# A change to a kernel

A Trainium2 kernel in raw Bass. Each change is traced through the code before it is run; then its result is given, and at the end why.

## The inputs

From the reference program:

~~~python
D_MODEL = 1024
BATCH = 1
SEQ = 1024
DEPTH = 1
DEC_BATCH = 8
DEC_SEQ = 8
PAST_LEN = 1024
PAGE_SIZE = 128
SB_HEADS = 8
SB_HEAD_DIM = 64
SB_WIDTH = SB_HEADS * SB_HEAD_DIM
SB_BLOCK = 128
SB_BIAS_INIT = -6.0
GLA_HEADS = 4
GLA_KEY_DIM = 64
GLA_VAL_DIM = 128
GLA_QK_WIDTH = GLA_HEADS * GLA_KEY_DIM
GLA_V_WIDTH = GLA_HEADS * GLA_VAL_DIM
GLA_GATE_RANK = 16
GLA_GATE_TEMP = 16.0
GLA_CHUNK = 16
MIX_WIDTH = SB_WIDTH + GLA_V_WIDTH
D_FF = 4 * D_MODEL
NORM_EPS = 1e-6
IN_SPLITS = (SB_WIDTH, SB_WIDTH, SB_WIDTH, GLA_QK_WIDTH, GLA_QK_WIDTH, GLA_V_WIDTH, GLA_V_WIDTH, GLA_GATE_RANK)
IN_WIDTH = 3 * SB_WIDTH + 2 * GLA_QK_WIDTH + 2 * GLA_V_WIDTH + GLA_GATE_RANK
kernel_name = "stickbreak_gla_hybrid_step"
_drawn_inputs = setup_inputs
def setup_inputs(seed: int = 0) -> dict:
    key = jax.random.key(seed)
    ks = jax.random.split(key, 24)
    n_pages = PAST_LEN // PAGE_SIZE
    n_used = DEC_BATCH * n_pages
    n_phys = n_used + max(1, n_used // 4)
    f32 = jnp.float32
    nrm = lambda k, s, sc: jax.random.normal(k, s, f32) * sc
    perm = jax.random.permutation(ks[7], n_phys)[:n_used].astype(jnp.int32)
    return {
        "x_prompt": nrm(ks[0], (BATCH, SEQ, D_MODEL), 1.0),
        "x_sample": nrm(ks[1], (DEC_BATCH, DEC_SEQ, D_MODEL), 1.0),
        "c_prompt": nrm(ks[2], (BATCH, D_MODEL), 1.0),
        "c_sample": nrm(ks[3], (DEC_BATCH, D_MODEL), 1.0),
        "cache_k": nrm(ks[4], (DEPTH, n_phys, PAGE_SIZE, SB_HEADS, SB_HEAD_DIM), 1.0),
        "cache_v": nrm(ks[5], (DEPTH, n_phys, PAGE_SIZE, SB_HEADS, SB_HEAD_DIM), 1.0),
        "state_gla": nrm(ks[6], (DEPTH, DEC_BATCH, GLA_HEADS, GLA_KEY_DIM, GLA_VAL_DIM), 0.3),
        "page_table": perm.reshape(DEC_BATCH, n_pages),
        "w_ada": nrm(ks[8], (DEPTH, D_MODEL, 6 * D_MODEL), 0.5 * D_MODEL ** -0.5),
        "b_ada": nrm(ks[9], (DEPTH, 6 * D_MODEL), 0.01),
        "g_mix": 1.0 + nrm(ks[10], (DEPTH, D_MODEL), 0.02),
        "w_in": nrm(ks[11], (DEPTH, D_MODEL, IN_WIDTH), D_MODEL ** -0.5),
        "b_sb": SB_BIAS_INIT + nrm(ks[20], (DEPTH, SB_HEADS), 0.5),
        "w_gla_gate": nrm(ks[12], (DEPTH, GLA_GATE_RANK, GLA_QK_WIDTH), GLA_GATE_RANK ** -0.5),
        "b_gla_gate": nrm(ks[13], (DEPTH, GLA_QK_WIDTH), 0.01),
        "g_gla_out": 1.0 + nrm(ks[14], (DEPTH, GLA_VAL_DIM), 0.02),
        "w_out": nrm(ks[15], (DEPTH, MIX_WIDTH, D_MODEL), MIX_WIDTH ** -0.5),
        "g_ffn": 1.0 + nrm(ks[16], (DEPTH, D_MODEL), 0.02),
        "w_up": nrm(ks[17], (DEPTH, D_MODEL, D_FF), D_MODEL ** -0.5),
        "w_down": nrm(ks[18], (DEPTH, D_FF, D_MODEL), D_FF ** -0.5),
        "g_final": 1.0 + nrm(ks[19], (D_MODEL,), 0.02),
    }
def setup_inputs(seed=0):
    import zlib
    import numpy as np
    out = dict(_drawn_inputs(seed))
    spreads = {}
    factors = {'cache_k': 3.261,
     'b_sb': 7.384,
     'b_gla_gate': 8.0,
     'g_gla_out': 26.539,
     'g_ffn': 6.151,
     'g_final': 7.956}
    for name, (base, spread) in spreads.items():
        noise = np.random.default_rng([zlib.crc32(name.encode()), seed]).standard_normal(out[name].shape)
        drawn = base * np.exp(spread * noise) if base else spread * noise
        out[name] = __import__('jax').numpy.asarray(drawn.astype(out[name].dtype))
    for name, factor in factors.items():
        out[name] = (out[name] * factor).astype(out[name].dtype)
    return out
~~~

## The kernel

This version passes the check below. Parts that the changes do not touch are left out, as marked.

~~~python
from contextlib import ExitStack, contextmanager
import concourse.bass as bass
from concourse import mybir
F32 = mybir.dt.float32
F32R = mybir.dt.float32r
BF16 = mybir.dt.bfloat16
ALU = mybir.AluOpType
ACT = mybir.ActivationFunctionType
P = 128
D = 1024
KD = D // P
TP = 1024
NSEQ, NEW = 8, 8
TS = NSEQ * NEW
T = TP + TS
NT = TP // P
PAGE = 128
NPAGE = 8
HEADS, HD = 8, 64
SB = HEADS * HD
GH, GK, GV = 4, 64, 128
RANK = 16
IN_W = 3 * SB + 2 * GH * GK + 2 * GH * GV + RANK
FF = 4096
# ... lines 25 to 28 left out
PANEL = 256
NMOD = 1 + NSEQ
CHUNKS = [(0, 384), (384, 384), (768, 320)]
# ... lines 32 to 34 left out
ROW_QG = 3 * SB
# ... lines 36 to 40 left out
VEC_B = 2 * KD + 3
SH1, SC1, GA1, SH2, SC2, GA2 = range(6)
class Program:
    def __init__(self, nc, io, ctx):
        self.nc, self.io, self.ctx = nc, io, ctx
        self.psum = ctx.enter_context(nc.psum_tensor("psum", [P, 8, 512], F32))
        self.bank = [self.psum[:, i, :] for i in range(8)]
        self.ident = self.sb("ident", [P, P])
        self.ident16 = self.sb("ident16", [P, P], BF16)
        self.causal16 = self.sb("causal16", [P, P], BF16)
        self.modT = self.sb("modT", [P, 6 * KD, NMOD])
        self.vecT = self.sb("vecT", [P, VEC_B + 6 * KD])
        self.cT = self.sb("cT", [P, KD, NMOD])
        self.mul1 = self.sb("mul1", [P, KD, NMOD])
        self.mul2 = self.sb("mul2", [P, KD, NMOD])
        self.sample_o = self.sb("sample_o", [P, 4, NSEQ, NEW])
        self.eps = self.sb("eps", [P, 1])
        self.projT = nc.dram_tensor("projT", [IN_W, T], F32, kind="Internal").ap()
        self.vgnat = nc.dram_tensor("vgnat", [T, GH * GV], F32, kind="Internal").ap()
    def sb(self, name, shape, dt=F32, ctx=None):
        return (ctx or self.ctx).enter_context(self.nc.sbuf_tensor(name, shape, dt))
    def sem(self, name):
        return self.nc.alloc_semaphore(name=name)
    @contextmanager
    def part(self):
        before = self.nc.snapshot_sems()
# ... lines 67 to 69 left out
    def mod(self, part, kc, row=0):
        return self.modT[:, part * KD + kc, row:row + 1]
# ... lines 72 to 79 left out
    def __init__(self, g, ctx, tag, buffers=None):
        self.raw = buffers.raw if buffers else [g.sb(f"{tag}_raw{i}", [P, KD, PANEL], ctx=ctx) for i in range(2)]
        self.hi = buffers.hi if buffers else [g.sb(f"{tag}_hi{i}", [P, KD, PANEL], F32R, ctx=ctx) for i in range(2)]
        self.lo = buffers.lo if buffers else [g.sb(f"{tag}_lo{i}", [P, KD, PANEL], F32R, ctx=ctx) for i in range(2)]
        self.loaded = [g.sem(f"{tag}_raw{i}_loaded") for i in range(2)]
        self.hi_done = g.sem(f"{tag}_hi_done")
        self.lo_done = g.sem(f"{tag}_lo_done")
# ... lines 87 to 96 left out
        last = pe.matmul(bank[0:NMOD, :], g.cT[:, k, :], w[:, k - k0, :], start=(k == 0), stop=(k == KD - 1))
# ... lines 98 to 100 left out
        last = pe.transpose(bank[:, c0 + m * NMOD:c0 + (m + 1) * NMOD], rows[:, m * P:(m + 1) * P], g.ident[0:NMOD, 0:NMOD])
    return last
def add_bias(dve, g, bank, c0, tile, n):
    bias = g.vecT[:, VEC_B + tile:VEC_B + tile + n].rearrange("p (m o) -> p m o", o=1).to_broadcast([P, n, NMOD])
# ... lines 105 to 110 left out
def stage_start(g, w_in):
# ... lines 112 to 114 left out
    xp = io["x_prompt"][0]
    xs = io["x_sample"].rearrange("s t d -> (s t) d")
    NCH = 2 * D // 512
    with ExitStack() as ctx:
        sb = lambda *a: g.sb(*a, ctx=ctx)
# ... lines 120 to 122 left out
        rows = [sb(f"ada_rows{i}", [NMOD, 512]) for i in range(2)]
        vec = sb("ada_vec", [VEC_B + 6 * KD, P])
        x = [sb(f"n1_x{i}", [P, D]) for i in range(9)]
        sq = sb("n1_sq", [P, D])
# ... lines 127 to 138 left out
        s_mm = g.sem("ada_chunk_summed")
# ... lines 140 to 142 left out
        s_x = [g.sem(f"n1_x{i}_loaded") for i in range(9)]
        s_ss = g.sem("n1_sumsq")
        s_ln = g.sem("n1_ln")
        s_rstd = g.sem("n1_rstd")
        s_xn = g.sem("n1_normed")
# ... lines 148 to 150 left out
        s_hi = g.sem("n1_hi")
        s_lo = g.sem("n1_lo")
        steps = [(gi, t0, n, k) for gi, (t0, n) in enumerate(GROUPS) for k in range(KD)]
        NB, NPR = 4, 2 * KD
# ... lines 155 to 280 left out
                def turn(j):
                    gi, t0, n, k = steps[j]
                    pe.wait_ge(s_xn, t0 + n)
                    if j >= NB:
                        pe.wait_ge(s_lo, j - NB + 1)
                    for i in range(n):
                        m = P if n > 1 else TS
                        last = pe.transpose(g.bank[j % NB][:, i * P:i * P + m], x[t0 + i][0:m, k * P:(k + 1) * P],
                                            g.ident[0:m, 0:m])
                    last.then_inc(s_tr, 1)
# ... lines 291 to 299 left out
def three_products(pe, out, w_hi, w_lo, x_hi, x_lo, k, nk):
    pe.matmul(out, w_hi, x_hi, start=(k == 0), stop=False)
    pe.matmul(out, w_hi, x_lo, start=False, stop=False)
    return pe.matmul(out, w_lo, x_hi, start=False, stop=(k == nk - 1))
# ... lines 304 to 306 left out
    NP = ROW_QG // PANEL
# ... lines 308 to 310 left out
        s_mm = g.sem("in_group_summed")
# ... lines 312 to 326 left out
                def low(i, s):
                    pool.wait_ge(w.hi_done, i + 1)
                    pool.tensor_tensor(w.lo[s][:], w.raw[s][:], w.hi[s][:], ALU.subtract).then_inc(w.lo_done, 1)
# ... lines 330 to 397 left out
                def round_hi(s, n, cols):
                    act.wait_ge(w.loaded[s], n * 16 + 16)
                    act.wait_ge(s_mm, n * 12 + s * 6 + 6)
                    act.copy(w.hi[s][:, :, cols], w.raw[s][:, :, cols]).then_inc(w.hi_done, 1)
# ... lines 402 to 416 left out
    def __init__(self, g, ctx):
        sb = lambda *a: g.sb(*a, ctx=ctx)
        self.g = g
        self.q = [sb(f"pa_q{i}", [P, TP]) for i in range(2)]
        self.k = [sb(f"pa_k{i}", [P, TP]) for i in range(2)]
        self.b = sb("pa_bias", [P, HEADS])
        self.b_hi = sb("pa_bias_hi", [P, HEADS], F32R)
        self.bias = sb("pa_bias_rows", [P, HEADS, P], F32R)
        self.ones = sb("pa_ones", [P, 512], F32R)
        self.made = sb("pa_tri_made", [P, P])
        self.tri = sb("pa_negtri", [P, P], F32R)
        self.pick = sb("pa_pick", [P, 2, P], F32R)
        self.spread = sb("pa_spread", [P, 2, P], F32R)
        self.later = [sb(f"pa_later{i}", [P, 512], F32R) for i in range(2)]
        self.loaded = [g.sem(f"pa_qk{i}_loaded") for i in range(2)]
        self.scaled = g.sem("pa_q_scaled")
        self.s_b = g.sem("pa_bias_loaded")
        self.s_bd = g.sem("pa_bias_rows_done")
        self.s_c = g.sem("pa_constants")
# ... lines 436 to 543 left out
def stage_project_gla_and_sample_attention(g):
# ... lines 545 to 547 left out
    PER = NTILE // (NSEQ // 2)
# ... lines 549 to 551 left out
    with ExitStack() as ctx:
        sb = lambda *a: g.sb(*a, ctx=ctx)
# ... lines 554 to 556 left out
        raw = [sb(f"pg_raw{i}", [P, KD, P]) for i in range(PER)]
# ... lines 558 to 586 left out
        s_hi = g.sem("pg_hi_done")
        s_lo = g.sem("pg_lo_done")
        s_mm = g.sem("pg_chunk_summed")
        s_ev = g.sem("pg_chunk_evacuated")
# ... lines 591 to 601 left out
        s_x = g.sem("sa_sums_subtracted")
# ... lines 603 to 613 left out
        O, ZN = g.bank[6], g.bank[7]
# ... lines 615 to 674 left out
                def low(n, m):
                    pool.wait_ge(s_hi, PER * n + m + 1)
                    pool.tensor_tensor(wlo[m][:], raw[m][:], whi[m][:], ALU.subtract).then_inc(s_lo, 1)
# ... lines 678 to 830 left out
                def high(n, m):
                    i = PER * n + m
                    act.wait_ge(s_raw[m], n * 16 + 16)
                    at_least(act, s_mm, 3 * (i - PER) + 3)
                    act.copy(whi[m][:], raw[m][:]).then_inc(s_hi, 1)
# ... lines 836 to 935 left out
def stage_prompt_attention(g, ops):
# ... lines 937 to 943 left out
    NZ, NA, NS, NW = 3, 3, 3, 3
    HALF = slice(0, HD), slice(HD, P)
# ... lines 946 to 953 left out
    def halves(u):
# ... lines 955 to 963 left out
    with ExitStack() as ctx:
        sb = lambda *a: g.sb(*a, ctx=ctx)
# ... lines 966 to 973 left out
        s_ln = g.sem("pa_ln")
# ... lines 975 to 985 left out
        C, O = g.bank[6], g.bank[7]
# ... lines 987 to 992 left out
        with g.nc.Block() as block:
# ... lines 994 to 1003 left out
            def _(pe):
                def score(u):
                    p, c, j = block_of(u)
                    n, x = width(u), left(c, j)
                    keys, cols = slice(j * P, (j + 1) * P), slice(c * 512 + x, (c + 1) * 512)
# ... lines 1009 to 1015 left out
                    for h in range(2):
                        done = pe.matmul(g.bank[2 * (u % NZ) + h][:, 0:n], ops.bias[HALF[h], 2 * p + h, :], ops.ones[HALF[h], 0:n],
# ... lines 1018 to 1024 left out
                def subtract_later(u):
                    p, c, j = block_of(u)
                    n = width(u)
                    for h in range(2):
# ... lines 1029 to 1031 left out
                        done = pe.matmul(out[:, 0:n], ops.tri[:], sl[:, u % NS, h, 0:n], start=False, stop=first(u),
                                         skip_group_check=True)
                        if not first(u):
                            x = left(c, j + 1)
                            pe.wait_ge(s_e, carries_before(u))
                            done = pe.matmul(out[:, x - left(c, j):n], ops.spread[:, h, :], later[(carries_before(u) - 1) % 2][:, x:512],
                                             start=False, stop=True, skip_group_check=True)
                        done.then_inc(s_y, 1)
                def carry(u):
# ... lines 1041 to 1045 left out
                    for h in range(2):
                        pe.matmul(C[:, x:512], ops.pick[:, h, :], sh[:, u % NS, h, 0:n], start=(first(u) and h == 0), stop=False,
                                  skip_group_check=True)
                        done = pe.matmul(C[:, x:512], ops.pick[:, h, :], sl[:, u % NS, h, 0:n], start=False, stop=True,
                                         skip_group_check=True)
                    done.then_inc(s_cs, 1)
                def multiply(u):
# ... lines 1053 to 1057 left out
                    for h in range(2):
                        head = (2 * p + h) * HD
                        done = pe.matmul(O[HALF[h], x:512], g.vnat[:, j, head:head + HD], w[:, u % NW, h, 0:n], start=first(u),
# ... lines 1061 to 1104 left out
            def _(dve):
# ... lines 1106 to 1118 left out
                def carry_lo(u):
# ... lines 1120 to 1122 left out
                    rows = HALF[1]
# ... lines 1124 to 1126 left out
                def output(u):
                    p, c, j = block_of(u)
                    cols = slice(c * 512, (c + 1) * 512)
# ... lines 1130 to 1143 left out
def stage_gla(g):
# ... lines 1145 to 1148 left out
    HALF = slice(0, GK), slice(GK, P)
    with ExitStack() as ctx:
        sb = lambda *a: g.sb(*a, ctx=ctx)
# ... lines 1152 to 1173 left out
        sq = sb("gl_sq", [P, GH, GV])
# ... lines 1175 to 1214 left out
        s_sq = g.sem("gl_squares")
# ... lines 1216 to 1230 left out
        s_x = g.sem("gl_sample_dve")
# ... lines 1232 to 1236 left out
        with nc.Block() as block:
# ... lines 1238 to 1317 left out
            def _(act):
                act.wait_ge(s_nb, 1)
                n = 0
                for m in range(2):
                    for c, (t0, tw) in enumerate(CHUNKS):
                        act.wait_ge(s_gate, 3 * m + c + 1)
                        act.activation(nx[:, m, t0:t0 + tw], g.bank[3 * m + c][:, 0:tw], ACT.Identity, scale=-1.0,
                                       bias=negb[:, m:m + 1]).then_inc(s_a, 1)
# ... lines 1326 to 1347 left out
                def copy_kn(i):
                    rows = P if i < NT else TS
# ... lines 1350 to 1353 left out
                def norms(i):
                    rows = P if i < NT else TS
# ... lines 1356 to 1395 left out
            def _(dve):
# ... lines 1397 to 1466 left out
                def scores(i):
                    rows = P if i < NT else TS
# ... lines 1469 to 1477 left out
                def normed(i):
                    rows = P if i < NT else TS
                    dve.wait_ge(s_rs, i + 1)
                    if i >= 2:
                        dve.wait_ge(s_ot, i - 1)
                    dve.tensor_tensor(on[i % 2][0:rows], OB[i % 2][0:rows].rearrange("t (h v) -> t h v", h=GH),
                                      rs[0:rows, i].rearrange("t (h o) -> t h o", o=1).to_broadcast([rows, GH, GV]),
                                      ALU.mult).then_inc(s_on, 1)
# ... lines 1486 to 1547 left out
            def _(pe):
# ... lines 1549 to 1553 left out
                def turn_keys(i):
                    rows = P if i < NT else TS
# ... lines 1556 to 1576 left out
                def output(i):
                    rows = P if i < NT else TS
# ... lines 1579 to 1607 left out
                def turn_out(i):
                    rows = P if i < NT else TS
# ... lines 1610 to 1641 left out
                        turn_out(i - 1)
                    if i + 2 < NADA:
                        ada(i + 2)
                turn_out(NT)
                pe.wait_ge(s_fin, N9)
                for s in range(NSEQ):
                    pe.wait_ge(s_km, s + 1)
                    for m in range(2):
# ... lines 1650 to 1671 stand in the diff
        s_xc = g.sem("out_x_copied")
        s_mm = g.sem("out_group_summed")
        s_ev = g.sem("out_added")
# ... lines 1675 to 1776 stand in the diff
                        dve.wait_ge(s_tm, kc + 1)
                        dve.tensor_tensor(g.x1T[:, kc, TP:T], g.x1T[:, kc, TP:T], t[:], ALU.add)
# ... lines 1779 to 1866 stand in the diff
    NG = FF // FB
    KF = FB // P
    NUP, NDN = 3 * KF, 3 * KD
    NGR = NUP + NDN
    NBANK = 6
    with ExitStack() as ctx:
        a_hi = g.sb("mlp_a_hi", [P, KF, T], F32R, ctx=ctx)
        a_lo = g.sb("mlp_a_lo", [P, KF, T], F32R, ctx=ctx)
# ... lines 1875 to 1880 stand in the diff
        s_ah = g.sem("mlp_a_hi_done")
        s_al = g.sem("mlp_a_lo_done")
        s_dn = g.sem("mlp_added")
        s_tm = g.sem("mlp_sample_scaled")
# ... lines 1885 to 1891 stand in the diff
            @block.sync
            def _(sp):
                def load(n, block_, p):
                    s = p % 2
                    sp.wait_ge(w.lo_done, n * 4 + (p - 1 if p >= 2 else p + 3))
                    if p < 2:
                        w.load(sp, w_up, bass.ds(block_ * FB + p * PANEL, PANEL), s)
                    else:
                        src = w_down[bass.ds(block_ * FB, FB), (p - 2) * 512:(p - 1) * 512].rearrange("(k p) c -> p k c", p=P)
                        sp.dma_start(down_view(w.raw[s]), src).then_inc(w.loaded[s], 16)
                with sp.Fori(0, NG - 1) as n:
# ... lines 1903 to 1906 left out
                load(NG - 1, NG - 1, 2)
                load(NG - 1, NG - 1, 3)
            def blocks(eng, split, work):
# ... lines 1910 to 1916 left out
                with eng.Fori(0, NG - 1) as n:
                    block_(n, True)
                block_(NG - 1, False)
            @block.gpsimd
            def _(pool):
                def split(n, p):
                    s = p % 2
                    pool.wait_ge(w.hi_done, n * 4 + p + 1)
                    pool.tensor_tensor(w.lo[s][:], w.raw[s][:], w.hi[s][:], ALU.subtract).then_inc(w.lo_done, 1)
                def work(n, p):
                    if p < 2:
                        for i, m, c in up_groups(p):
                            t0, tw = CHUNKS[c]
# ... lines 1930 to 1935 stand in the diff
                act.sem_inc(s_al, 3)
                def split(n, p):
                    s = p % 2
                    act.wait_ge(w.loaded[s], (n * 2 + p // 2) * 16 + 16)
                    act.wait_ge(s_mm, n * NGR + (NGR + slot_free(p)))
                    act.copy(w.hi[s][:], w.raw[s][:]).then_inc(w.hi_done, 1)
                def work(n, p):
                    if p < 2:
                        def hi(i, m, c):
                            t0, tw = CHUNKS[c]
# ... lines 1946 to 1951 stand in the diff
                            act.wait_ge(s_al, n * NUP + i + 1)
                            act.activation(r[i % 3][:, 0:tw], g.bank[i % NBANK][:, 0:tw], ACT.Relu).then_inc(s_re, 1)
                            if before:
# ... lines 1955 to 1968 stand in the diff
                        kc, c = divmod(i, 3)
                        t0, tw = CHUNKS[c]
                        pw = min(tw, TP - t0)
                        b = g.bank[(NUP + i) % NBANK]
                        dve.wait_ge(s_mm, NGR + n * NGR + NUP + i + 1)
                        dve.wait_ge(s_dn, n * NDN + i + 1)
                        if c == 2:
                            t = tmp[kc % 2]
                            dve.tensor_tensor(by_seq(t[:]), by_seq(b[:, pw:tw]), seq_row(g.modT[:, GA2 * KD + kc, 1:NMOD]),
                                              ALU.mult).then_inc(s_tm, 1)
                            dve.wait_ge(s_tm, n * KD + kc + 3)
                            dve.tensor_tensor(g.x1T[:, kc, TP:T], g.x1T[:, kc, TP:T], t[:], ALU.add)
                        out = g.x1T[:, kc, t0:t0 + pw]
                        dve.scalar_tensor_tensor(out=out, in0=b[:, 0:pw], scalar=g.mod(GA2, kc), in1=out, op0=ALU.mult,
                                                 op1=ALU.add).then_inc(s_dn, 1)
            @block.tensor
            def _(pe):
                pe.sem_inc(s_mm, NGR)
                with pe.Fori(0, NG) as n:
                    def bank_free(i):
                        p = i - NBANK
                        if p < 0:
                            pe.wait_ge(s_dn, n * NDN + NDN + p + 1)
                        elif p < NUP:
                            pe.wait_ge(s_re, n * NUP + p + 1)
                        else:
                            pe.wait_ge(s_dn, n * NDN + NDN + p - NUP + 1)
                    for u in range(2):
                        pe.wait_ge(w.lo_done, n * 4 + u + 1)
# ... lines 1998 to 2003 stand in the diff
                                                      h_hi[:, k, t0:t0 + tw], h_lo[:, k, t0:t0 + tw], k, KD)
                            last.then_inc(s_mm, 1)
                    for d in range(2):
                        pe.wait_ge(w.lo_done, n * 4 + d + 3)
                        hi, lo = down_view(w.hi[d]), down_view(w.lo[d])
                        for j in range(NDN // 2):
                            m, c = divmod(j, 3)
                            i = NUP + d * NDN // 2 + j
                            t0, tw = CHUNKS[c]
                            bank_free(i)
# ... lines 2014 to 2020 stand in the diff
def stage_final(g):
    nc, io = g.nc, g.io
    N9 = NT + 1
    yp = io["y_prompt"][0]
    ys = io["y_sample"].rearrange("s t d -> (s t) d")
    with ExitStack() as ctx:
        sb = lambda *a: g.sb(*a, ctx=ctx)
        gain = sb("fin_gain", [P, D])
        sq = [sb(f"fin_sq{i}", [P, D]) for i in range(2)]
        ss = sb("fin_ss", [P, N9, 2])
        rs = sb("fin_rstd", [P, N9])
        y = [sb(f"fin_y{i}", [P, D]) for i in range(3)]
        s_g = g.sem("fin_gain_loaded")
        s_tr = g.sem("fin_turned")
        s_sq = g.sem("fin_squared")
        s_su = g.sem("fin_summed")
        s_ln = g.sem("fin_ln")
# ... lines 2038 to 2040 left out
        with nc.Block() as block:
            @block.sync
            def _(sp):
                sp.dma_start(gain[:], io["g_final"].rearrange("(o d) -> o d", o=1).to_broadcast([P, D])).then_inc(s_g, 16)
# ... lines 2045 to 2062 left out
            def _(act):
                for i in range(N9):
                    w = P if i < NT else TS
                    for half in range(2):
# ... lines 2067 to 2069 left out
                        act.activation(sq[i % 2][0:w, half * 512:half * 512 + 512], g.bank[(2 * i + half) % 8][0:w], ACT.Square,
                                       accum_out=ss[0:w, i, half:half + 1]).then_inc(s_sq, 1)
                    act.wait_ge(s_su, i + 1)
                    act.activation(rs[0:w, i:i + 1], rs[0:w, i:i + 1], ACT.Ln, scale=1.0 / D, bias=g.eps[0:w]).then_inc(s_ln, 1)
                    act.wait_ge(s_ln, i + 1)
                    act.activation(rs[0:w, i:i + 1], rs[0:w, i:i + 1], ACT.Exp, scale=-0.5).then_inc(s_rs, 1)
            @block.vector
            def _(dve):
                dve.wait_ge(s_g, 16)
                for i in range(N9):
                    w = P if i < NT else TS
                    dve.wait_ge(s_sq, 2 * i + 2)
                    dve.tensor_tensor(rs[0:w, i:i + 1], ss[0:w, i, 0:1], ss[0:w, i, 1:2], ALU.add).then_inc(s_su, 1)
# ... lines 2083 to 2085 left out
                    for half in range(2):
                        cols = slice(half * 512, half * 512 + 512)
                        dve.scalar_tensor_tensor(out=y[i % 3][0:w, cols], in0=g.bank[(2 * i + half) % 8][0:w], scalar=rs[0:w, i:i + 1],
                                                 in1=gain[0:w, cols], op0=ALU.mult, op1=ALU.mult).then_inc(s_y, 1)
def build(nc, io):
    with ExitStack() as ctx:
        g = Program(nc, io, ctx)
        g.op_hi = g.sb("op_hi", [P, KD, T], F32R)
        g.op_lo = g.sb("op_lo", [P, KD, T], F32R)
        with ExitStack() as c:
            w_in = Panels(g, c, "in")
            stage_start(g, w_in)
            stage_project_in(g, w_in, g.op_hi, g.op_lo)
        with g.part():
            stage_project_gla_and_sample_attention(g)
        with ExitStack() as c:
            g.vnat = g.sb("vnat", [P, NT + 1, SB], ctx=c)
            with g.part():
                ops = PairOperands(g, c)
                stage_natural(g, ops)
                stage_prompt_attention(g, ops)
        stage_gla(g)
        g.x1T = g.sb("x1T", [P, KD, T])
# ... lines 2109 to 2116 stand in the diff
        ("state_prompt", (1, 1, GH, GK, GV)),
        ("k_sample", (1, NSEQ, NEW, HEADS, HD)), ("v_sample", (1, NSEQ, NEW, HEADS, HD)),
        ("state_sample", (1, NSEQ, GH, GK, GV))]
INS = ["x_prompt", "x_sample", "c_prompt", "c_sample", "cache_k", "cache_v", "state_gla", "page_table", "w_ada", "b_ada",
       "g_mix", "w_in", "b_sb", "w_gla_gate", "b_gla_gate", "g_gla_out", "w_out", "g_ffn", "w_up", "w_down", "g_final"]
def kernel(**inputs):
    import numpy as np
    from concourse import bacc
# ... lines 2125 to 2127 left out
    for name in INS:
        a = np.ascontiguousarray(inputs[name])
        arrays[f"in_{name}"] = a
        io[name] = nc.dram_tensor(f"in_{name}", a.shape, mybir.dt.from_np(a.dtype), kind="ExternalInput").ap()
    for name, shape in OUTS:
        io[name] = nc.dram_tensor(name, shape, F32, kind="ExternalOutput").ap()
# ... lines 2134 to 2136 left out
~~~

## The check

Each version is built for the chip and then run in the instruction-level simulator with its race detector on. The run must end, and the outputs must be finite and agree with the reference within bounds. A version can fail by a data race, a semaphore race, a deadlock, NaN or inf, wrong values, a read of memory that it has not written, or a refusal by the build. The simulator fills memory that was never written with NaN and refuses most reads of bytes that still belong to an earlier tile.

## Change 1, to the kernel above

~~~diff
--- before.py
+++ after.py
@@ -1650,22 +1650,101 @@
                         last = pe.matmul(g.bank[s][:, 2 * m * GV:(2 * m + 2) * GV], kem[s % 2][:, m * P:(m + 1) * P],
                                          v[NT % 3][0:TS, 2 * m * GV:(2 * m + 2) * GV], start=True, stop=True)
                     last.then_inc(s_xp, 1)
-def stage_project_out_and_norm(g, w, w_mlp):
+class SecondNorm:
+    def __init__(self, g, ctx):
+        self.g = g
+        self.rb = g.sb("n2_rstd", [P, T], ctx=ctx)
+        self.s_rb = g.sem("n2_rstd_done")
+        self.s_ln = g.sem("n2_ln")
+        self.s_xn = g.sem("n2_normed")
+        self.s_hi = g.sem("n2_hi")
+        self.s_md = g.sem("n2_modulated")
+        self.s_lop = g.sem("n2_pool_lo")
+        self.s_lod = g.sem("n2_dve_lo")
+        self.s_sn = g.sem("n2_sample_steps")
+    def buffers(self, xn, mod):
+        self.xn, self.mod = xn, mod
+    def piece(self, j):
+        c, k = divmod(j, KD)
+        t0, tw = CHUNKS[c]
+        return k, slice(t0, min(t0 + tw, TP)), min(tw, TP - t0)
+    def rstd(self, act, c, bank):
+        t0, tw = CHUNKS[c]
+        act.activation(self.rb[:, t0:t0 + tw], bank[:, 0:tw], ACT.Ln, scale=1.0 / D, bias=self.g.eps[:]).then_inc(self.s_ln, 1)
+        act.wait_ge(self.s_ln, c + 1)
+        act.activation(self.rb[:, t0:t0 + tw], self.rb[:, t0:t0 + tw], ACT.Exp, scale=-0.5).then_inc(self.s_rb, 1)
+    def normed(self, dve, j):
+        g = self.g
+        k, cols, w = self.piece(j)
+        dve.wait_ge(self.s_rb, j // KD + 1)
+        if j >= 4:
+            if j % 2:
+                dve.wait_ge(self.s_lod, j // 2 - 1)
+            else:
+                dve.wait_ge(self.s_md, j // 2 - 1)
+        if j % 2:
+            dve.scalar_tensor_tensor(out=self.xn[j % 4][:, 0:w], in0=g.x1T[:, k, cols], scalar=g.mul2[:, k, 0:1],
+                                     in1=self.rb[:, cols], op0=ALU.mult, op1=ALU.mult).then_inc(self.s_xn, 1)
+        else:
+            dve.tensor_tensor(self.xn[j % 4][:, 0:w], g.x1T[:, k, cols], self.rb[:, cols], ALU.mult).then_inc(self.s_xn, 1)
+    def high(self, act, j):
+        g = self.g
+        k, cols, w = self.piece(j)
+        act.wait_ge(self.s_xn, j + 1)
+        if j % 2:
+            act.activation(g.op_hi[:, k, cols], self.xn[j % 4][:, 0:w], ACT.Identity, bias=g.mod(SH2, k)).then_inc(self.s_hi, 1)
+            return
+        if j >= 4:
+            act.wait_ge(self.s_lop, j // 2 - 1)
+        for out, done in ((g.op_hi[:, k, cols], self.s_hi), (self.mod[j // 2 % 2][:, 0:w], self.s_md)):
+            act.activation(out, self.xn[j % 4][:, 0:w], ACT.Identity, scale=g.mul2[:, k, 0:1], bias=g.mod(SH2, k)).then_inc(done, 1)
+    def low_dve(self, dve, j):
+        g = self.g
+        k, cols, w = self.piece(j)
+        dve.wait_ge(self.s_hi, j + 1)
+        dve.scalar_tensor_tensor(out=g.op_lo[:, k, cols], in0=self.xn[j % 4][:, 0:w], scalar=g.mod(SH2, k),
+                                 in1=g.op_hi[:, k, cols], op0=ALU.add, op1=ALU.subtract).then_inc(self.s_lod, 1)
+    def low_pool(self, pool, j):
+        g = self.g
+        k, cols, w = self.piece(j)
+        pool.wait_ge(self.s_md, j // 2 + 1)
+        pool.tensor_tensor(g.op_lo[:, k, cols], self.mod[j // 2 % 2][:, 0:w], g.op_hi[:, k, cols], ALU.subtract).then_inc(self.s_lop, 1)
+    def samples(self, dve, xsn):
+        g = self.g
+        rows = lambda a: a.rearrange("p k (s o) -> p k s o", o=1).to_broadcast([P, KD, NSEQ, NEW])
+        seqs = xsn.rearrange("p k (s t) -> p k s t", s=NSEQ)
+        hi, lo = g.op_hi[:, :, TP:T], g.op_lo[:, :, TP:T]
+        rstd = self.rb[:, TP:T].rearrange("p (o t) -> p o t", o=1).to_broadcast([P, KD, TS])
+        dve.wait_ge(self.s_rb, 3)
+        dve.tensor_tensor(xsn, g.x1T[:, :, TP:T], rstd, ALU.mult).then_inc(self.s_sn, 1)
+        dve.wait_ge(self.s_sn, 1)
+        dve.tensor_tensor(seqs, seqs, rows(g.mul2[:, :, 1:NMOD]), ALU.mult).then_inc(self.s_sn, 1)
+        dve.wait_ge(self.s_sn, 2)
+        dve.tensor_tensor(seqs, seqs, rows(g.modT[:, SH2 * KD:(SH2 + 1) * KD, 1:NMOD]), ALU.add).then_inc(self.s_sn, 1)
+        dve.wait_ge(self.s_sn, 3)
+        dve.tensor_copy(hi, xsn).then_inc(self.s_sn, 1)
+        dve.wait_ge(self.s_sn, 4)
+        dve.tensor_tensor(lo, xsn, hi, ALU.subtract).then_inc(self.s_sn, 1)
+    def wait_chunk(self, pe, c):
+        pe.wait_ge(self.s_lop, 4 * c + 4)
+        pe.wait_ge(self.s_lod, 4 * c + 4)
+        if c == 2:
+            pe.wait_ge(self.s_sn, 5)
+def stage_project_out_and_norm(g, w, w_mlp, n2):
     nc, io = g.nc, g.io
     w_out = io["w_out"][0]
     xp = io["x_prompt"][0]
     xs = io["x_sample"].rearrange("s t d -> (s t) d")
+    NC = len(CHUNKS)
     NP = D // PANEL
-    WIN = [(0, 512), (512, 512)]
+    NL = NC * NP
     with ExitStack() as ctx:
         x = [g.sb(f"out_x{i}", [P, D], ctx=ctx) for i in range(9)]
         tmp = [g.sb(f"out_tmp{i}", [P, TS], ctx=ctx) for i in range(2)]
         sq = [g.sb(f"out_sq{i}", [P, CHUNKS[0][1]], ctx=ctx) for i in range(2)]
         ones = g.sb("out_ones", [P, P], ctx=ctx)
-        rb = g.sb("out_rstd", [P, T], ctx=ctx)
-        xn = [x[i][:, 0:512] for i in range(4)]
-        mod = [x[4 + i][:, 0:512] for i in range(3)]
-        xsn = x[7][:, 0:512].rearrange("p (k t) -> p k t", k=KD)
+        halves = [x[i][:, h * 512:h * 512 + 384] for i in range(3) for h in range(2)]
+        n2.buffers(halves[0:4], halves[4:6])
         s_x = [g.sem(f"out_x{i}_loaded") for i in range(9)]
         s_c = g.sem("out_ones_set")
         s_xt = g.sem("out_x_transposed")
@@ -1675,102 +1754,88 @@
         s_tm = g.sem("out_sample_scaled")
         s_sq = g.sem("out_squared")
         s_ss = g.sem("out_squares_summed")
-        s_ln = g.sem("n2_ln")
-        s_rb = g.sem("n2_rstd_done")
-        s_xn = g.sem("n2_normed")
-        s_md = g.sem("n2_modulated")
-        s_hi = g.sem("n2_hi")
-        s_lop = g.sem("n2_pool_lo")
-        s_lod = g.sem("n2_dve_lo")
-        s_sn = g.sem("n2_sample_steps")
-        turns = [None] + [(k, t0) for k in range(KD) for t0 in (0, 4)]
-        groups = [(k, c) for k in range(KD) for c in range(3)]
-        pieces = [(k, t0, tw) for t0, tw in WIN for k in range(KD)]
+        groups = [(c, k) for c in range(NC) for k in range(KD)]
+        NG = len(groups)
+        def normed_at(j):
+            return [] if j < 10 or j >= NG or not 2 <= j % KD < 6 else [j - KD - 2 + j % KD - 2, j - KD - 2 + j % KD - 1]
         with nc.Block() as block:
             @block.sync
             def _(sp):
-                def panel(p):
-                    sp.dma_start(w.raw[p % 2][:], w_out[:, p * PANEL:(p + 1) * PANEL].rearrange("(k p) c -> p k c", p=P)).then_inc(w.loaded[p % 2], 16)
+                def panel(l):
+                    p = l % NP
+                    sp.dma_start(w.raw[l % 2][:], w_out[:, p * PANEL:(p + 1) * PANEL].rearrange("(k p) c -> p k c", p=P)).then_inc(w.loaded[l % 2], 16)
                 panel(0)
-                sp.dma_start(x[8][0:TS], xs).then_inc(s_x[8], 16)
-                for i in range(8):
+                for i in range(3):
                     sp.dma_start(x[i][:], xp[i * P:(i + 1) * P]).then_inc(s_x[i], 16)
                 panel(1)
-                for p in range(2, NP):
-                    sp.wait_ge(w.lo_done, p - 1)
-                    panel(p)
+                for i in range(3, 8):
+                    sp.dma_start(x[i][:], xp[i * P:(i + 1) * P]).then_inc(s_x[i], 16)
+                sp.dma_start(x[8][0:TS], xs).then_inc(s_x[8], 16)
+                for l in range(2, NL):
+                    sp.wait_ge(w.lo_done, l - 1)
+                    panel(l)
                 for p in range(2):
-                    sp.wait_ge(w.lo_done, NP - 1 + p)
+                    sp.wait_ge(w.lo_done, NL - 1 + p)
                     w_mlp.load(sp, io["w_up"][0], slice(p * PANEL, (p + 1) * PANEL), p)
             @block.gpsimd
             def _(pool):
+                def lo(l):
+                    pool.wait_ge(w.hi_done, l + 1)
+                    pool.tensor_tensor(w.lo[l % 2][:], w.raw[l % 2][:], w.hi[l % 2][:], ALU.subtract).then_inc(w.lo_done, 1)
                 pool.memset(ones[:], 1.0).then_inc(s_c, 1)
-                for p in range(NP):
-                    pool.wait_ge(w.hi_done, p + 1)
-                    pool.tensor_tensor(w.lo[p % 2][:], w.raw[p % 2][:], w.hi[p % 2][:], ALU.subtract).then_inc(w.lo_done, 1)
+                for l in range(2):
+                    lo(l)
+                for j in range(NG):
+                    for piece in normed_at(j):
+                        if piece % 2 == 0:
+                            n2.low_pool(pool, piece)
+                    if j % 2 and j // 2 + 2 < NL:
+                        lo(j // 2 + 2)
                 w_mlp.first_lo(pool)
-                for j, (k, t0, tw) in enumerate(pieces):
-                    if j % 2 == 0:
-                        pool.wait_ge(s_md, j // 2 + 1)
-                        pool.tensor_tensor(g.op_lo[:, k, t0:t0 + tw], mod[j // 2 % 3], g.op_hi[:, k, t0:t0 + tw], ALU.subtract).then_inc(s_lop, 1)
             @block.scalar
             def _(act):
-                def round_hi(p):
-                    act.wait_ge(w.loaded[p % 2], 16 * (p // 2 + 1))
-                    if p >= 2:
-                        act.wait_ge(s_mm, 6 * (p - 1))
-                    act.copy(w.hi[p % 2][:], w.raw[p % 2][:]).then_inc(w.hi_done, 1)
+                def round_hi(l):
+                    act.wait_ge(w.loaded[l % 2], 16 * (l // 2 + 1))
+                    if l >= 2:
+                        act.wait_ge(s_mm, 2 * (l - 1))
+                    act.copy(w.hi[l % 2][:], w.raw[l % 2][:]).then_inc(w.hi_done, 1)
                 def copy_turn(j):
+                    c, k = groups[j]
+                    t0, tw = CHUNKS[c]
                     act.wait_ge(s_xt, j + 1)
-                    b = g.bank[3 + j % 2]
-                    if j == 0:
-                        act.copy(g.x1T[:, :, TP:T], b[:].rearrange("p (k t) -> p k t", k=KD)).then_inc(s_xc, 1)
-                    else:
-                        k, t0 = turns[j]
-                        act.copy(g.x1T[:, k, t0 * P:(t0 + 4) * P], b[:]).then_inc(s_xc, 1)
+                    act.copy(g.x1T[:, k, t0:t0 + tw], g.bank[3 + j % 2][:, 0:tw]).then_inc(s_xc, 1)
                 round_hi(0)
-                for j in range(5):
+                for j in range(2):
                     copy_turn(j)
                 round_hi(1)
-                for k in range(KD):
-                    for c, (t0, tw) in enumerate(CHUNKS):
-                        j = 3 * k + c
-                        act.wait_ge(s_ev, j + 1)
-                        if j >= 2:
-                            act.wait_ge(s_ss, j - 1)
-                        act.activation(sq[j % 2][:, 0:tw], g.x1T[:, k, t0:t0 + tw], ACT.Square).then_inc(s_sq, 1)
-                    if k + 2 < KD:
-                        copy_turn(2 * k + 5)
-                        copy_turn(2 * k + 6)
-                    if k % 2 and k // 2 + 2 < NP:
-                        round_hi(k // 2 + 2)
-                    if k == KD - 2:
-                        act.wait_ge(s_mm, 6 * (NP - 1))
+                for j, (c, k) in enumerate(groups):
+                    t0, tw = CHUNKS[c]
+                    if j % 2 and j // 2 + 2 < NL:
+                        round_hi(j // 2 + 2)
+                    if j == NG - 3:
+                        act.wait_ge(s_mm, NG - 2)
                         w_mlp.first_hi(act)
-                for c, (t0, tw) in enumerate(CHUNKS):
-                    act.wait_ge(s_ss, 3 * (KD - 1) + c + 1)
-                    act.activation(rb[:, t0:t0 + tw], g.bank[5 + c][:, 0:tw], ACT.Ln, scale=1.0 / D, bias=g.eps[:]).then_inc(s_ln, 1)
-                for c, (t0, tw) in enumerate(CHUNKS):
-                    act.wait_ge(s_ln, c + 1)
-                    act.activation(rb[:, t0:t0 + tw], rb[:, t0:t0 + tw], ACT.Exp, scale=-0.5).then_inc(s_rb, 1)
-                for j, (k, t0, tw) in enumerate(pieces):
-                    act.wait_ge(s_xn, j + 1)
-                    if j % 2:
-                        act.activation(g.op_hi[:, k, t0:t0 + tw], xn[j % 4], ACT.Identity, bias=g.mod(SH2, k)).then_inc(s_hi, 1)
-                        continue
-                    if j >= 6:
-                        act.wait_ge(s_lop, j // 2 - 2)
-                    for out, done in ((g.op_hi[:, k, t0:t0 + tw], s_hi), (mod[j // 2 % 3], s_md)):
-                        act.activation(out, xn[j % 4], ACT.Identity, scale=g.mul2[:, k, 0:1], bias=g.mod(SH2, k)).then_inc(done, 1)
+                    act.wait_ge(s_ev, j + 1)
+                    if j >= 2:
+                        act.wait_ge(s_ss, j - 1)
+                    act.activation(sq[j % 2][:, 0:tw], g.x1T[:, k, t0:t0 + tw], ACT.Square).then_inc(s_sq, 1)
+                    if j + 2 < NG:
+                        copy_turn(j + 2)
+                    if j > KD and k == 1:
+                        act.wait_ge(s_ss, j - 1)
+                        n2.rstd(act, c - 1, g.bank[4 + c])
+                    for piece in normed_at(j):
+                        n2.high(act, piece)
+                act.wait_ge(s_ss, NG)
+                n2.rstd(act, NC - 1, g.bank[4 + NC])
             @block.vector
             def _(dve):
-                for j, (kc, c) in enumerate(groups):
+                for j, (c, kc) in enumerate(groups):
                     t0, tw = CHUNKS[c]
                     pw = min(tw, TP - t0)
-                    b = g.bank[c]
+                    b = g.bank[j % 3]
                     dve.wait_ge(s_mm, j + 1)
-                    if c < 2:
-                        dve.wait_ge(s_xc, 2 * kc + 2 + c)
+                    dve.wait_ge(s_xc, j + 1)
                     if c == 2:
                         t = tmp[kc % 2]
                         dve.tensor_tensor(by_seq(t[:]), by_seq(b[:, pw:tw]), seq_row(g.modT[:, GA1 * KD + kc, 1:NMOD]), ALU.mult).then_inc(s_tm, 1)
@@ -1779,88 +1844,50 @@
                     out = g.x1T[:, kc, t0:t0 + pw]
                     dve.scalar_tensor_tensor(out=out, in0=b[:, 0:pw], scalar=g.mod(GA1, kc), in1=out, op0=ALU.mult,
                                              op1=ALU.add).then_inc(s_ev, 1)
-                def low(j):
-                    k, t0, tw = pieces[j]
-                    dve.wait_ge(s_hi, j + 1)
-                    dve.scalar_tensor_tensor(out=g.op_lo[:, k, t0:t0 + tw], in0=xn[j % 4], scalar=g.mod(SH2, k),
-                                             in1=g.op_hi[:, k, t0:t0 + tw], op0=ALU.add, op1=ALU.subtract).then_inc(s_lod, 1)
-                for j, (k, t0, tw) in enumerate(pieces):
-                    if j % KD == 0:
-                        dve.wait_ge(s_rb, 3 if t0 else 2)
-                    if j >= 4:
-                        if j % 2:
-                            dve.wait_ge(s_lod, j // 2 - 1)
-                        else:
-                            dve.wait_ge(s_md, j // 2 - 1)
-                    if j % 2:
-                        dve.scalar_tensor_tensor(out=xn[j % 4], in0=g.x1T[:, k, t0:t0 + tw], scalar=g.mul2[:, k, 0:1],
-                                                 in1=rb[:, t0:t0 + tw], op0=ALU.mult, op1=ALU.mult).then_inc(s_xn, 1)
-                    else:
-                        dve.tensor_tensor(xn[j % 4], g.x1T[:, k, t0:t0 + tw], rb[:, t0:t0 + tw], ALU.mult).then_inc(s_xn, 1)
-                    if j >= 3 and j % 2:
-                        low(j - 2)
-                low(len(pieces) - 1)
-                rows = lambda a: a.rearrange("p k (s o) -> p k s o", o=1).to_broadcast([P, KD, NSEQ, NEW])
-                seqs = xsn.rearrange("p k (s t) -> p k s t", s=NSEQ)
-                hi, lo = g.op_hi[:, :, TP:T], g.op_lo[:, :, TP:T]
-                rstd = rb[:, TP:T].rearrange("p (o t) -> p o t", o=1).to_broadcast([P, KD, TS])
-                dve.tensor_tensor(xsn, g.x1T[:, :, TP:T], rstd, ALU.mult).then_inc(s_sn, 1)
-                dve.wait_ge(s_sn, 1)
-                dve.tensor_tensor(seqs, seqs, rows(g.mul2[:, :, 1:NMOD]), ALU.mult).then_inc(s_sn, 1)
-                dve.wait_ge(s_sn, 2)
-                dve.tensor_tensor(seqs, seqs, rows(g.modT[:, SH2 * KD:(SH2 + 1) * KD, 1:NMOD]), ALU.add).then_inc(s_sn, 1)
-                dve.wait_ge(s_sn, 3)
-                dve.tensor_copy(hi, xsn).then_inc(s_sn, 1)
-                dve.wait_ge(s_sn, 4)
-                dve.tensor_tensor(lo, xsn, hi, ALU.subtract)
+                    for piece in normed_at(j):
+                        n2.normed(dve, piece)
+                    for piece in normed_at(j):
+                        if piece % 2:
+                            n2.low_dve(dve, piece)
             @block.tensor
             def _(pe):
                 def turn(j):
+                    c, k = groups[j]
                     b = g.bank[3 + j % 2]
                     if j >= 2:
                         pe.wait_ge(s_xc, j - 1)
-                    if j == 0:
-                        pe.wait_ge(s_x[8], 16)
-                        for k in range(KD):
-                            last = pe.transpose(b[:, k * TS:(k + 1) * TS], x[8][0:TS, k * P:(k + 1) * P], g.ident[0:TS, 0:TS])
-                    else:
-                        k, t0 = turns[j]
-                        for i in range(4):
-                            if k == 0:
-                                pe.wait_ge(s_x[t0 + i], 16)
-                            last = pe.transpose(b[:, i * P:(i + 1) * P], x[t0 + i][:, k * P:(k + 1) * P], g.ident[:])
+                    for i in range(3):
+                        m = P if 3 * c + i < NT else TS
+                        if k == 0:
+                            pe.wait_ge(s_x[3 * c + i], 16)
+                        last = pe.transpose(b[:, i * P:i * P + m], x[3 * c + i][0:m, k * P:(k + 1) * P], g.ident[0:m, 0:m])
                     last.then_inc(s_xt, 1)
                 def sum_squares(j):
-                    k, c = groups[j]
+                    c, k = groups[j]
                     tw = CHUNKS[c][1]
                     pe.wait_ge(s_sq, j + 1)
                     pe.matmul(g.bank[5 + c][:, 0:tw], ones[:], sq[j % 2][:, 0:tw], start=(k == 0), stop=(k == KD - 1)).then_inc(s_ss, 1)
                 turn(0)
                 turn(1)
                 pe.wait_ge(s_c, 1)
-                for j, (kc, c) in enumerate(groups):
-                    p, m = divmod(kc, 2)
+                for j, (c, kc) in enumerate(groups):
+                    l, m = divmod(j, 2)
                     t0, tw = CHUNKS[c]
-                    if j % 6 == 0:
-                        pe.wait_ge(w.lo_done, p + 1)
+                    if m == 0:
+                        pe.wait_ge(w.lo_done, l + 1)
                     if j >= 3:
                         pe.wait_ge(s_ev, j - 2)
                     for k in range(KD):
                         cols = slice(m * P, (m + 1) * P)
-                        last = three_products(pe, g.bank[c][:, 0:tw], w.hi[p % 2][:, k, cols], w.lo[p % 2][:, k, cols],
+                        last = three_products(pe, g.bank[j % 3][:, 0:tw], w.hi[l % 2][:, k, cols], w.lo[l % 2][:, k, cols],
                                               g.op_hi[:, k, t0:t0 + tw], g.op_lo[:, k, t0:t0 + tw], k, KD)
                     last.then_inc(s_mm, 1)
-                    if j == 0:
-                        for t in range(2, 5):
-                            turn(t)
-                    if j >= 2:
-                        sum_squares(j - 2)
-                    if c == 2 and kc + 2 < KD:
-                        turn(2 * kc + 5)
-                        turn(2 * kc + 6)
-                sum_squares(len(groups) - 2)
-                sum_squares(len(groups) - 1)
-def stage_mlp(g, w, h_hi, h_lo):
+                    if j + 2 < NG:
+                        turn(j + 2)
+                    if j >= 1:
+                        sum_squares(j - 1)
+                sum_squares(NG - 1)
+def stage_mlp(g, w, h_hi, h_lo, n2):
     nc, io = g.nc, g.io
     w_up, w_down = io["w_up"][0], io["w_down"][0]
     FB = 512
@@ -1875,6 +1902,9 @@
         r = [g.sb(f"mlp_relu{i}", [P, 384], ctx=ctx) for i in range(3)]
         q = [g.sb(f"mlp_sq{i}", [P, 384], ctx=ctx) for i in range(3)]
         tmp = [g.sb(f"mlp_tmp{i}", [P, TS], ctx=ctx) for i in range(2)]
+        xsn = g.sb("n2_samples", [P, KD, TS], ctx=ctx)
+        n2.buffers([q[0], q[1], q[2], r[0]], [r[1], r[2]])
+        last_chunk = range(2 * KD, 3 * KD)
         s_mm = g.sem("mlp_group_summed")
         s_re = g.sem("mlp_relu_done")
         s_sq = g.sem("mlp_squared")
@@ -1885,7 +1915,9 @@
         def down_view(t):
             return t[:].rearrange("p k c -> p (k c)").rearrange("p (k c) -> p k c", k=KF)
         def up_groups(u):
-            return [(u * NUP // 2 + m * 3 + c, 2 * u + m, c) for m in range(2) for c in range(3)]
+            return [(u * NUP // 2 + c * 2 + m, 2 * u + m, c) for c in range(3) for m in range(2)]
+        def up_index(m, c):
+            return m // 2 * NUP // 2 + c * 2 + m % 2
         def slot_free(q_):
             return [NUP + NDN // 2 - NGR, 0, NUP // 2, NUP][q_]
         with nc.Block() as block:
@@ -1930,6 +1962,9 @@
                             pool.wait_ge(s_ah, n * NUP + i + 1)
                             pool.tensor_tensor(a_lo[:, m, t0:t0 + tw], q[i % 3][:, 0:tw], a_hi[:, m, t0:t0 + tw],
                                                ALU.subtract).then_inc(s_al, 1)
+                for j in last_chunk:
+                    if j % 2 == 0:
+                        n2.low_pool(pool, j)
                 blocks(pool, split, work)
             @block.scalar
             def _(act):
@@ -1946,6 +1981,8 @@
                             act.wait_ge(s_sq, n * NUP + i + 1)
                             act.copy(a_hi[:, m, t0:t0 + tw], q[i % 3][:, 0:tw]).then_inc(s_ah, 1)
                         before = None
+                        act.wait_ge(n2.s_lop, 12)
+                        act.wait_ge(n2.s_lod, 12)
                         for i, m, c in up_groups(p):
                             tw = CHUNKS[c][1]
                             act.wait_ge(s_mm, NGR + n * NGR + i + 1)
@@ -1955,14 +1992,23 @@
                                 hi(*before)
                             before = (i, m, c)
                         hi(*before)
+                for j in last_chunk:
+                    n2.high(act, j)
                 blocks(act, split, work)
             @block.vector
             def _(dve):
                 dve.sem_inc(s_dn, NDN)
                 dve.sem_inc(s_tm, 2)
+                for j in last_chunk:
+                    n2.normed(dve, j)
+                    if j % 2 and j > 2 * KD + 1:
+                        n2.low_dve(dve, j - 2)
+                n2.low_dve(dve, 3 * KD - 1)
+                n2.samples(dve, xsn[:])
+                dve.wait_ge(n2.s_lop, 12)
                 with dve.Fori(0, NG) as n:
                     for i in range(NUP):
-                        tw = CHUNKS[i % 3][1]
+                        tw = CHUNKS[i // 2 % 3][1]
                         dve.wait_ge(s_re, n * NUP + i + 1)
                         dve.tensor_tensor(q[i % 3][:, 0:tw], r[i % 3][:, 0:tw], r[i % 3][:, 0:tw], ALU.mult).then_inc(s_sq, 1)
                     for i in range(NDN):
@@ -1998,6 +2044,8 @@
                         for i, m, c in up_groups(u):
                             t0, tw = CHUNKS[c]
                             bank_free(i)
+                            if c == 2:
+                                n2.wait_chunk(pe, 2)
                             cols = slice((m % 2) * P, (m % 2 + 1) * P)
                             for k in range(KD):
                                 last = three_products(pe, g.bank[i % NBANK][:, 0:tw], w.hi[u][:, k, cols], w.lo[u][:, k, cols],
@@ -2014,7 +2062,7 @@
                             cols = slice(m * P, (m + 1) * P)
                             for k in range(KF):
                                 if d == 0 and j < 3:
-                                    pe.wait_ge(s_al, 3 + n * NUP + 3 * k + c + 1)
+                                    pe.wait_ge(s_al, 3 + n * NUP + up_index(k, c) + 1)
                                 last = three_products(pe, g.bank[i % NBANK][:, 0:tw], hi[:, k, cols], lo[:, k, cols],
                                                       a_hi[:, k, t0:t0 + tw], a_lo[:, k, t0:t0 + tw], k, KF)
                             last.then_inc(s_mm, 1)
@@ -2109,8 +2157,9 @@
         with ExitStack() as c:
             w_out = Panels(g, c, "out")
             w_mlp = Panels(g, c, "mlp", w_out)
-            stage_project_out_and_norm(g, w_out, w_mlp)
-            stage_mlp(g, w_mlp, g.op_hi, g.op_lo)
+            n2 = SecondNorm(g, c)
+            stage_project_out_and_norm(g, w_out, w_mlp, n2)
+            stage_mlp(g, w_mlp, g.op_hi, g.op_lo, n2)
         stage_final(g)
 OUTS = [("y_prompt", (1, TP, D)), ("y_sample", (NSEQ, NEW, D)),
         ("k_prompt", (1, 1, TP, HEADS, HD)), ("v_prompt", (1, 1, TP, HEADS, HD)),
~~~

### Trace

1. Hunks, in order.
   - SecondNorm is new: `rb` [P, T], eight `n2_*` semaphores, and helpers over four `xn` and two `mod` buffers.
   - The output stage goes chunk-major: 12 panel loads, group banks `j % 3`, turns in banks 3 and 4, square sums in banks 5 to 7. `x[0..2]` halves become `xn`/`mod`.
   - DVE, Act, Pool, PE and SP loops are rewritten, with chunks 0 and 1 normed inside.
   - MLP: `xsn` is new, `r`/`q` lend themselves to chunk 2, up groups become chunk-major, `up_index` is new, and `n2` waits are added.
   - `build`: `n2` is allocated beside the panels.

2. Space, as growth lands in the MLP.
   - Constants: 512+256+256+1728+268+288+288+288+1024+4 = 4912 bytes.
   - `op_hi`/`op_lo` 69632, `x1T` 34816, panels 49152, giving 158512 with the constants.
   - `a_hi`/`a_lo` 34816, `r`/`q` 9216, `tmp` 512, `xsn` 2048, `rb` 4352. The total is 209456.
   - The Trainium skill's SBUF page gives about 208 KiB usable. That leaves about 3,400, more than slight rounding per tensor would take. The output stage is 158512+4352+40960 = 203824. It fits.

3. Panel recycling.
   - SP load l waits `lo_done >= l - 1`, so panel l-2 has been split. `round_hi(l)` waits `s_mm >= 2*(l - 1)`: l=2 needs 2, l=11 needs 20. Panel l-2 served groups 2l-4 and 2l-3, so the last is counted. Pool had read that hi too, since the PE waited `lo_done`.
   - Can Act's `round_hi` stall the PE? At Act step i odd it needs group i. Group i needs `s_ev >= i-2`, an earlier turn, and a panel rounded at least two steps before. Step 19: group 19 uses panel 9, rounded at step 15. No cycle.
   - `first_hi` at step 21 waits `s_mm >= 22`, so groups 20 and 21 on slot 0 are over. Its body is left out; its old guard, 18 groups out of 24, also freed only slot 0.

4. Turns, group banks and sums.
   - `turn(j)` waits `s_xc >= j-1`, so `copy_turn(j-2)` has emptied that bank. For c=2 the third transpose is `x[8][0:64]`, columns 256:320, matching `tw` 320 and x1T 768:1088. The `k == 0` wait covers all three loads.
   - Group j waits `s_ev >= j-2`, so group j-3 has left bank `j % 3`; the sample read precedes that increment on DVE.
   - `sum_squares(j-1)` follows group j and waits `s_sq >= j`, from Act step j-1, which needs only `s_ev >= j`, `s_ss >= j-2` and, when odd, group j-1. All are earlier on the PE, so it moves on.
   - Act's `rstd` at j=9 reads `bank[4+1]`, bank 5, after `s_ss >= 8`; j=17 reads bank 6 after 16; the end reads bank 7 after 24. PE has moved to the next bank by then, so there is no collision.

5. `tmp[kc % 2]` is now reused two groups later rather than six, and the add reading it carries no increment. Is the overwrite ordered? DVE waits `s_xc >= j+1`; `copy_turn(j)` is Act step j-2, after `act.wait_ge(s_ev, j + 1)` there, meaning group j-2's final op, behind its add. Closed by that chain.

6. `normed_at`: j=10 gives 0,1; 11 gives 2,3; 12 gives 4,5; 13 gives 6,7; 18 gives 8,9; 21 gives 14,15; 22 none. Sixteen pieces, each once.
   - Do `xn`/`mod` in `x[0..2]` clobber a load? Turns 0 to 7 alone read those tiles; DVE at j=10 waited `s_mm >= 11`, behind them on the PE.
   - Do writes to `op_hi` 0:384 hit live matmul operands? Groups 8 to 23 read columns from 384 up, and groups 0 to 7 are done. Chunk 1 is normed from j=18, after groups 8 to 15.

7. Piece buffers: normed(8) waits `s_md >= 3`, piece 4, the last user of `xn[0]`. normed(9) waits `s_lod >= 3`, piece 5. high(4) waits `s_lop >= 1`, piece 0 out of `mod[0]`. Each count matches.
   - Deadlock at j=18: DVE sits in `low_dve(9)` until `s_hi >= 10`. Act step 18 needs `s_ev >= 19`, already given, and turn 20, which follows group 18 (already waited on). Then high(8) needs `s_lop >= 3`, old pieces. It advances. Pool's `lo(11)` at j=19 needs Act's step 19 rounding, ahead of high(10) there but after the high(8) that Pool step 18 wants; the orders agree.

8. MLP chunk 2, pieces 16 to 23: width 256, fitting `q`/`r` of 384.
   - normed(20) waits `s_md >= 9`, piece 16; normed(21) waits `s_lod >= 9`, piece 17, lowered at j=19; normed(23) waits 10, piece 19, lowered at j=21. high(20) waits `s_lop >= 9`, piece 16. The drain works.
   - Who then overwrites `r`? Act, after `n2.s_lop >= 12` and `n2.s_lod >= 12`, covering Pool's `r[1]`, `r[2]` and DVE's `r[0]`. Does `q` get overwritten under Act's high(20) or high(22)? DVE waits `s_re`, which follows those Act waits; `s_lod` 12 required `s_hi` 24. Ordered. DVE's own `s_lop` wait is additional.
   - Pool and Act finish these pieces before `blocks`, so nothing in the blocks is awaited first.

9. Does PE read `op_hi`/`op_lo` of chunk 2 early? `if c == 2: n2.wait_chunk(pe, 2)` demands lop 12, lod 12 and `s_sn` 5; `samples` makes exactly five increments. Chunks 0 and 1 were finished in the preceding Block, whose boundary code is not printed, though the pre-change hand-over relied on it as well. For chunk 1, lod 8 is met before that DVE stream ends.

10. Reordered up groups: `i = u*6 + c*2 + m`, ascending 0 to 11. DVE's `CHUNKS[i // 2 % 3]` at i=0, 5, 6, 11 gives 0, 2, 0, 2, right. `up_index(3, 2)` = 18//2... corrected: `m // 2 * NUP // 2` is (1*12)//2 = 6, plus 4, plus 1, so 11, the last. `up_index(2, 0)` = 6. The down matmul waits 3+n*12+index+1, matching the initial `sem_inc(s_al, 3)`. `r`, `q` and banks rotate by i alone, so their waits hold.

11. Constants in the `Fori` waits are monotone totals, satisfied on later trips. Each n2 semaphore has one incrementing engine. Operands keep their legal kinds: Pool touches SBUF only, and paired DVE inputs start at partition 0.

12. No fault was found. The riskiest new access is Act's write of `r` over buffers lent to chunk 2, closed by `act.wait_ge(n2.s_lop, 12)` and `act.wait_ge(n2.s_lod, 12)`. What remains open is the left-out `first_hi`/`blocks` bodies and the margin of about 3.3 KiB. The forecast is a pass.

Verdict before the run: it passes the check (chance of passing: 85 in 100).

### Result

The version passed the check. It also gave the right result on a Trainium2 chip.

## Why change 1 passed

A near version read memory that it had not written, or went out of bounds:

~~~text
RuntimeError: Attempt to read data for sbuf tensor mlp_sq2 (id: 183) accessed memory that's potentially conflicting with
  - ada2_w1 (line 61, 
~~~

From that version to this one:

~~~diff
--- before.py
+++ after.py
@@ -2009,5 +2009,5 @@
                 with dve.Fori(0, NG) as n:
                     for i in range(NUP):
-                        tw = CHUNKS[i % 3][1]
+                        tw = CHUNKS[i // 2 % 3][1]
                         dve.wait_ge(s_re, n * NUP + i + 1)
                         dve.tensor_tensor(q[i % 3][:, 0:tw], r[i % 3][:, 0:tw], r[i % 3][:, 0:tw], ALU.mult).then_inc(s_sq, 1)
~~~

The easiest place to break was the width of the squared tile in the MLP. `up_groups` now numbers groups `u * NUP // 2 + c * 2 + m`, so group i has chunk `i // 2 % 3`. Act's ReLU, Act's `hi` and Pool take their width from `CHUNKS[c][1]`. DVE gets only i, and `tw = CHUNKS[i // 2 % 3][1]` keeps its width equal to theirs.

The near version kept `i % 3`. At i=2 the chunk is 1, width 384, but `CHUNKS[2]` gives 320. Act writes all of `r[2][:, 0:384]`, DVE squares only 320 columns into `q[2]`, and `hi` copies `q[2][:, 0:384]`. Columns 320:384 of `mlp_sq2` had no writer: as a borrowed `xn` buffer `q[2]` took only `0:w`, with w=256 for chunk 2. The message names `mlp_sq2` and bytes conflicting with `ada2_w1`, which fits. That Act's `hi` copy is the reader is likely; the message as printed does not name the instruction. The rule, that most reads of bytes still belonging to an earlier tile are refused, comes from the check. The near version on a chip is not run.

The borrowed buffers are held by Act's waits `n2.s_lop, 12` and `n2.s_lod, 12` before it overwrites `r`, and by DVE's `s_re` wait before it overwrites `q`.

The trace in hindsight. The forecast was right. Step 10 checks the deciding line, but only at i=0, 5, 6 and 11. There `i % 3` gives 0, 2, 0, 2, the same as `i // 2 % 3`, so those trips would have passed the near version too; i=2 (chunk 1 against 2) tells them apart.

Step 4 is false in "needs only `s_ev >= j`, `s_ss >= j-2` and, when odd, group j-1": on odd steps up to 19 `round_hi` also waits on `w.loaded[l % 2]`. SP issues that load once panel l-2 has been split (`lo_done >= l - 1`), which happens earlier, so no cycle follows.

Step 9 rested on unprinted Block boundary code, and steps 3 and 12 left `first_hi` and `blocks` unseen. The pass settles these, and the margin of about 3,400 bytes, for this version.

To carry over. When a loop order is changed so that a flat index maps to a chunk differently, recompute the chunk on every engine that derives it from the index, at a trip where the old and new formulas differ.
